# A change to a kernel

A Trainium2 kernel in Tile. Each change is traced through the code before it is run; then its result is given, and at the end why.

## The inputs

From the reference program:

~~~python
D_MODEL = 2048
BATCH = 1
SEQ = 512
DEPTH = 1
PLE_DIM = 256
SG_HEADS = 4
SG_HEAD_DIM = 128
SG_WIDTH = SG_HEADS * SG_HEAD_DIM
SG_CHUNK = 128
SC_GROUPS = 4
SC_GROUP_DIM = 128
SC_WIDTH = SC_GROUPS * SC_GROUP_DIM
SC_KERNEL = 3
GDN_HEADS = 8
GDN_HEAD_DIM = 128
GDN_WIDTH = GDN_HEADS * GDN_HEAD_DIM
GDN_CONV = 4
GDN_CHUNK = 64
MIX_WIDTH = SG_WIDTH + SC_WIDTH + GDN_WIDTH
D_FF = 4 * D_MODEL
EPS = 1e-6
IN_SIZES = (2 * SG_WIDTH, 3 * SC_WIDTH, 3 * GDN_WIDTH, GDN_WIDTH, GDN_HEADS, GDN_HEADS)
IN_COLS = int(sum(IN_SIZES))
IN_SPLITS = [int(s) for s in np.cumsum(IN_SIZES)[:-1]]
kernel_name = "hybrid_sgu_shortconv_gdn_block"
_first_inputs = setup_inputs
_narrow_inputs = setup_inputs
~~~

The reference program's inputs, by name, type and shape:

~~~text
x: float32 [1, 512, 2048]
p: float32 [1, 1, 512, 256]
norm_mix: float32 [1, 2048]
w_in: float32 [1, 2048, 6672]
sg_ln_g: float32 [1, 512]
sg_ln_b: float32 [1, 512]
sg_w: float32 [1, 4, 128, 128]
sg_b: float32 [1, 4, 128]
sc_conv: float32 [1, 3, 512]
gdn_conv: float32 [1, 4, 3072]
gdn_a_log: float32 [1, 8]
gdn_dt_bias: float32 [1, 8]
gdn_norm: float32 [1, 128]
out_norm_a: float32 [1, 512]
out_norm_b: float32 [1, 512]
w_o: float32 [1, 2048, 2048]
norm_ffn: float32 [1, 2048]
w_ff1: float32 [1, 2048, 8192]
w_ff2: float32 [1, 8192, 2048]
norm_ple: float32 [1, 2048]
w_ple_gate: float32 [1, 2048, 2048]
w_ple_proj: float32 [1, 256, 2048]
norm_final: float32 [2048]
~~~

## The kernel

This version passes the check below. Parts that the changes do not touch are left out, as marked.

~~~python
from contextlib import ExitStack
import numpy as np
import concourse.bass as bass
import concourse.tile as tile
from concourse import mybir
from concourse.masks import make_identity
from concourse._compat import with_exitstack
F32 = mybir.dt.float32
F32R = mybir.dt.float32r
U8 = mybir.dt.uint8
AF = mybir.ActivationFunctionType
ALU = mybir.AluOpType
AX = mybir.AxisListType
PSUM = bass.MemoryType.PSUM
P = 128
S = 512
NT = S // P
D = 2048
KD = D // P
DFF = 8192
H = 8
# ... lines 22 to 28 stand in the diff
    low = np.zeros((P, P), np.float32)
    for l in range(NLEV):
        b = 1 << l
        low[((i // (2 * b)) == (j // (2 * b))) & ((i & b) != 0) & ((j & b) == 0)] = l + 1
    return low
@with_exitstack
def hybrid_block(ctx: ExitStack, tc: tile.TileContext, x, p, norm_mix, w_in, sg_ln_g, sg_ln_b, sg_w,
                 sg_b, sc_conv, gdn_conv, gdn_a_log, gdn_dt_bias, gdn_norm, out_norm_a, out_norm_b,
                 w_o, norm_ffn, w_ff1, w_ff2, norm_ple, w_ple_gate, w_ple_proj, norm_final,
# ... lines 38 to 40 left out
    norm_mix, w_in, sg_ln_g, sg_ln_b, sg_w, sg_b = (a[0] for a in (norm_mix, w_in, sg_ln_g, sg_ln_b, sg_w, sg_b))
    sc_conv, gdn_conv = sc_conv[0], gdn_conv[0]
    w_o, w_ff1, w_ff2, w_ple_gate, w_ple_proj = (a[0] for a in (w_o, w_ff1, w_ff2, w_ple_gate, w_ple_proj))
    out = out[0]
    const = ctx.enter_context(tc.tile_pool(name="const", bufs=1))
    dram = ctx.enter_context(tc.tile_pool(name="dram", bufs=1, space=bass.MemoryType.DRAM))
    r1 = ctx.enter_context(tc.tile_pool(name="r1", bufs=1))
    r2 = ctx.enter_context(tc.tile_pool(name="r2", bufs=2))
    wst = ctx.enter_context(tc.tile_pool(name="wst", bufs=3))
    small = ctx.enter_context(tc.tile_pool(name="small", bufs=2))
    xt = [r2.tile([P, 2, D], F32, name="r2") for _ in range(2)]
    with tc.high_priority():
        for tt in range(NT):
            nc.sync.dma_start(xt[tt // 2][:, tt % 2], x[tt * P:(tt + 1) * P])
    ident = const.tile([P, P], F32, name="ident")
    make_identity(nc, ident)
    ones = const.tile([P, P], F32, name="ones")
    nc.vector.memset(ones, 1.0)
    triu = const.tile([P, P], F32, name="triu")
    strict = const.tile([P, P], F32, name="strict")
    nc.gpsimd.affine_select(triu, ones, pattern=[[1, P]], compare_op=ALU.is_ge, fill=0.0, base=0,
                            channel_multiplier=-1)
    nc.gpsimd.affine_select(strict, ones, pattern=[[-1, P]], compare_op=ALU.is_gt, fill=0.0, base=0,
                            channel_multiplier=1)
# ... lines 65 to 76 left out
    for nm, src in (("gcw", gdn_conv.rearrange("j (g q) -> (j g) q", q=P)),
                    ("scw", sc_conv.rearrange("j (g q) -> (j g) q", q=P)),
                    ("ona", out_norm_a.rearrange("o (g q) -> (o g) q", q=P)),
                    ("onb", out_norm_b.rearrange("o (g q) -> (o g) q", q=P)),
                    ("gno", gdn_norm), ("sgb", sg_b)):
# ... lines 82 to 90 left out
    def rstd(dst, ssq, n, count):
        ms = small.tile([P, n], F32, name="rs_ms")
        nc.vector.tensor_scalar(ms, ssq, 1.0 / count, EPS, ALU.mult, ALU.add)
        nc.gpsimd.tensor_tensor(dst, ms, mhalf[:, :n], ALU.pow)
    def bc(ap, n):
        return ap.unsqueeze(2).broadcast_to([ap.shape[0], ap.shape[1], n])
    def mid(ap, n):
        return ap.unsqueeze(1).broadcast_to([ap.shape[0], n, ap.shape[1]])
    def wload(shape, parts, dst=None):
        n = int(np.prod(shape))
        def view(t):
            t = t[:, :n]
            if len(shape) == 2:
                return t.rearrange("q (a b) -> q a b", a=shape[0])
            return t.rearrange("q (a b c) -> q a b c", a=shape[0], b=shape[1])
        raw = wst.tile([P, 1024], F32, name="wraw", bufs=2)
        if dst is None:
            dst = view(wst.tile([P, 1024], F32R, name="wh")), view(wst.tile([P, 1024], F32R, name="wl"))
        rv = view(raw)
        with tc.high_priority(offset=2000):
            for sel, src in parts:
                nc.sync.dma_start(sel(rv), src)
            nc.scalar.copy(dst[0], rv)
            nc.vector.tensor_tensor(dst[1], rv, dst[0].bitcast(F32), ALU.subtract)
        return dst
    def seg_parts(wdram, segs, k0, kc):
        parts = []
        o = 0
        for c0, c in segs:
            parts.append((lambda v, o=o, c=c: v[:, :, o:o + c],
# ... lines 121 to 126 stand in the diff
        nc.tensor.matmul(ps, al, bh, start=False, stop=stop)
    def split(dh, dl, src, scale=None):
        if scale is None:
            nc.scalar.copy(dh, src)
            nc.vector.tensor_tensor(dl, src, dh.bitcast(F32), ALU.subtract)
        else:
            nc.scalar.activation(dh, src, AF.Copy, scale=scale)
            nc.vector.scalar_tensor_tensor(dl, src, scale, dh.bitcast(F32), ALU.mult, ALU.subtract)
    def transpose_split(pool, tag, src, th, tl, kt, tt):
        ps = pool.tile([P, 4, P], F32, name=tag)
# ... lines 137 to 143 stand in the diff
    nc.tensor.transpose(ps[:, :nrows], rows[:nrows], ident[:nrows, :nrows])
    ccol = const.tile([P, P], F32, name="ccol")
    nc.vector.tensor_copy(ccol[:, :nrows], ps[:, :nrows])
    def cslice(nm):
        r0, n = cols[nm]
        return ccol[:, r0:r0 + n]
    ona, onb, gno, sgb = (cslice(nm) for nm in ("ona", "onb", "gno", "sgb"))
    scw = cslice("scw").rearrange("q (j g) -> q j g", j=3)
    gcw = cslice("gcw").rearrange("q (j g) -> q j g", j=4)
    XH = r1.tile([P, KD, S], F32R, name="XH")
# ... lines 154 to 168 stand in the diff
            for a in range(kc):
                k = k0 + a
                for b in range(nb):
                    ps = psums[b]
# ... lines 173 to 178 stand in the diff
                    for b, c in enumerate(cols)]
        return src
    def token_outer(wdram, segs, xh, xl, nk, kc, pool, tags, name, evac):
        n = sum(c for _, c in segs)
        rh = pool.tile([P, nk, n], F32R, name=tags[0])
        rl = pool.tile([P, nk, n], F32R, name=tags[1])
        for k0 in range(0, nk, kc):
            wload((kc, n), seg_parts(wdram, segs, k0, kc), dst=(rh[:, k0:k0 + kc], rl[:, k0:k0 + kc]))
        for tt in range(NT):
            ps = name()
# ... lines 189 to 196 stand in the diff
    uvg = uvp.tile([P, NT, 1024], F32, name="uvg")
    def gelu(tt, ps, o, n):
        nc.scalar.activation(uvg[:, tt, o:o + n], ps[:, :n], AF.Gelu_apprx_tanh)
    xctx = ExitStack()
    xp = xctx.enter_context(tc.tile_pool(name="xp", bufs=1))
    scr = xp.tile([P, 2, D], F32, name="scr")
    gm = scr[:, 0]
    with tc.high_priority():
        nc.scalar.dma_start(gm, norm_mix.unsqueeze(0).broadcast_to([P, D]))
    for tt in range(NT):
        xv = xt[tt // 2][:, tt % 2]
        ssq = small.tile([P, 1], F32, name="xssq")
        nc.scalar.activation(scr[:, 1], xv, AF.Square, accum_out=ssq)
        rs = small.tile([P, 1], F32, name="xrs")
        rstd(rs, ssq, 1, D)
        nc.vector.scalar_tensor_tensor(xv, xv, rs, gm, ALU.mult, ALU.mult)
        for k in range(0, KD, 4):
            transpose_split(pg, "g", xv[:, k * P:(k + 4) * P], XH, XL, k, tt)
    with tc.tile_pool(name="w0", bufs=1) as w0:
        def evac0(tt, ps):
            nc.vector.tensor_copy(ab[:, tt], ps[:, 292:308])
            gelu(tt, ps, 0, 292)
# ... lines 219 to 292 stand in the diff
        nc.scalar.activation(t2, bv, AF.Exp, scale=-1.0)
        nc.scalar.activation(nea, alog, AF.Exp)
        nc.vector.tensor_scalar(t2, t2, 1.0, None, ALU.add)
        nc.vector.reciprocal(beta, t2)
        nc.vector.tensor_scalar(t2, t1, 1.0, None, ALU.add)
        nc.scalar.activation(g, t2, AF.Ln)
        nc.vector.tensor_scalar(t2, t2, -1.0, None, ALU.add)
        nc.vector.tensor_scalar(m8, t2, 0.0, None, ALU.is_equal)
        nc.vector.tensor_scalar(t3, t2, 1e-30, None, ALU.max)
        nc.vector.reciprocal(t3, t3)
        nc.vector.tensor_tensor(g, g, t1, ALU.mult)
        nc.vector.tensor_tensor(g, g, t3, ALU.mult)
# ... lines 305 to 310 stand in the diff
        nc.tensor.matmul(ps[:, 1], strict, gf, start=True, stop=True)
# ... lines 312 to 347 stand in the diff
                nc.tensor.transpose(ps[:, n], src[:, n * P:(n + 1) * P], ident)
            return ps
        def back(src):
            return to_token(src.rearrange("q a b -> q (a b)"))
        def ssq_of(src, nm, junk=None):
            r = gd.tile([P, NT], F32, name=nm, bufs=2)
            for n in range(NT):
# ... lines 355 to 367 stand in the diff
            kps = to_token(f["k"])
            kt = gd.tile([P, NT, P], F32, name="kt", bufs=2)
            nc.scalar.copy(kt, kps)
            kss = ssq_of(kps, "kss")
            krs = gd.tile([P, NT], F32, name="krs", bufs=2)
            rstd(krs, kss, NT, 1.0)
            br = gd.tile([P, NT], F32, name="br", bufs=2)
# ... lines 375 to 384 stand in the diff
            AT = gd.tile([P, NT, P], F32, name="AT", bufs=2)
            nc.vector.scalar_tensor_tensor(AT, ps, -1.0, dec, ALU.mult, ALU.mult)
            nc.sync.dma_start(mats(atd[h]), AT)
# ... lines 388 to 402 stand in the diff
            rstd(qrs, qss, NT, 1.0)
            nc.vector.tensor_scalar(qrs, qrs, float(P) ** -0.5, None, ALU.mult)
            tb = gd.tile([nb, BASE, BASE], F32, name="tb")
            nc.gpsimd.tensor_copy(tb, eyeb)
            for j in range(BASE - 1):
                m = BASE - 1 - j
                pr = gd.tile([nb, BASE, BASE], F32, name="tbp", bufs=2)
                nc.vector.tensor_tensor(pr[:, :m, :j + 1], blk[:, j, j + 1:].unsqueeze(2).broadcast_to([nb, m, j + 1]),
# ... lines 411 to 421 stand in the diff
            nc.vector.tensor_tensor(etr, e3[:, 1, :, h], krs, ALU.mult)
            eg, el = e3[:, 0, :, h], e3[:, 2, :, h]
# ... lines 424 to 445 stand in the diff
                    w = gd.tile([P, P], F32, name="w")
# ... lines 447 to 452 stand in the diff
                nc.scalar.copy(vw, ps)
# ... lines 454 to 459 stand in the diff
                    if n:
                        nc.vector.scalar_tensor_tensor(st2, st, el[:, n:n + 1], ps, ALU.mult, ALU.add)
                    else:
                        nc.vector.tensor_copy(st2, ps)
                if n:
                    ps = pg.tile([P, P], F32, name="g")
                    nc.tensor.matmul(ps, qs, st, start=True, stop=True)
                    nc.scalar.activation(o[:, n], ps, AF.Copy, scale=eg[:, n:n + 1])
                ps = pg.tile([P, P], F32, name="g")
                nc.tensor.matmul(ps, inT[:, n], vw, start=True, stop=True)
                if n:
                    nc.vector.tensor_tensor(o[:, n], o[:, n], ps, ALU.add)
                else:
                    nc.vector.tensor_copy(o[:, n], ps)
                if n < NT - 1:
                    st = st2
            oss = ssq_of(o, "oss", junk=gd.tile([P, NT, P], F32, name="pr"))
            cc = gd.tile([P, NT], F32, name="cc", bufs=2)
            nc.vector.tensor_tensor(cc, qrs, qrs, ALU.mult)
            nc.vector.tensor_tensor(cc, cc, oss, ALU.mult)
            ors = gd.tile([P, NT], F32, name="ors", bufs=2)
# ... lines 481 to 533 stand in the diff
        return hc
    def grow(src, c):
# ... lines 536 to 547 stand in the diff
        r = res.tile([P, NT], F32, name=nm)
# ... lines 549 to 579 stand in the diff
                split(hidH[:, gq * 4 + b], hidL[:, gq * 4 + b], ps[b])
        last = ch == NCH - 1
        if last:
# ... lines 583 to 629 stand in the diff
_OUTS = [((1, 512, 2048), 'float32')]
def kernel(**inputs):
    import concourse.bacc as bacc
    from concourse.bass_utils import run_bass_kernel_spmd
    nc = bacc.Bacc("TRN2", target_bir_lowering=False, num_devices=1)
    arrays, args = {}, []
    named = [(n, np.ascontiguousarray(inputs[n])) for n in _INS] + [("lev_masks", block_levels())]
    for name, a in named:
        arrays[f"in_{name}_dram"] = a
        args.append(nc.dram_tensor(f"in_{name}_dram", a.shape, mybir.dt.from_np(a.dtype), kind="ExternalInput").ap())
    for i, (shape, dtype) in enumerate(_OUTS):
        args.append(nc.dram_tensor(f"out_{i}_dram", shape, mybir.dt.from_np(np.dtype(dtype)), kind="ExternalOutput").ap())
# ... lines 642 to 645 left out
~~~

## The check

Each version is built for the chip and then run in the instruction-level simulator with its race detector on. The run must end, and the outputs must be finite and agree with the reference within bounds. A version can fail by a data race, a semaphore race, a deadlock, NaN or inf, wrong values, a read of memory that it has not written, or a refusal by the build. The simulator fills memory that was never written with NaN and refuses most reads of bytes that still belong to an earlier tile. Tile gives a tile its slot at its first write; tiles of one tag take their slots in the order in which the code first writes them, while other ready work may be reordered; a deadlock over slots is found when the kernel is built.

## Change 1, to the kernel above

~~~diff
--- before.py
+++ after.py
@@ -22,7 +22,9 @@
 EPS = 1e-6
 SG0, SC0, QKV0, Z0, AB0 = 0, 1024, 2560, 5632, 6656
 NLEV = 7
+WAIT = 6
 BASE = 16
+PUMP = 2
 def block_levels():
     i = np.arange(P)[:, None]
     j = np.arange(P)[None, :]
@@ -121,6 +123,21 @@
                           wdram[k0 * P:(k0 + kc) * P, c0:c0 + c].rearrange("(a q) c -> q a c", q=P)))
             o += c
         return parts
+    bg = []
+    count = [0]
+    def pump():
+        for gen in list(bg):
+            try:
+                next(gen)
+            except StopIteration:
+                bg.remove(gen)
+    def drain():
+        while bg:
+            pump()
+    def tick():
+        count[0] += 1
+        if count[0] % PUMP == 0:
+            pump()
     def mm3(ps, ah, al, bh, bl, start, stop):
         nc.tensor.matmul(ps, ah, bh, start=start, stop=False)
         nc.tensor.matmul(ps, ah, bl, start=False, stop=False)
@@ -137,7 +154,7 @@
         for q in range(4):
             nc.tensor.transpose(ps[:, q], src[:, q * P:(q + 1) * P], ident)
         split(th[:, kt:kt + 4, tt * P:(tt + 1) * P], tl[:, kt:kt + 4, tt * P:(tt + 1) * P], ps)
-    pp = ExitStack()
+    pp = ctx
     pd = pp.enter_context(tc.tile_pool(name="pd", bufs=4, space=PSUM))
     pg = pp.enter_context(tc.tile_pool(name="pg", bufs=4, space=PSUM))
     ps = pg.tile([P, P], F32, name="g")
@@ -154,15 +171,18 @@
     XL = r1.tile([P, KD, S], F32R, name="XL")
     def mix(k):
         return mixH[k // 8][:, k % 8], mixL[k // 8][:, k % 8]
-    def token_major(wdram, segs, xh, xl, nk, psums, kc, sel=lambda k: k):
+    def token_major(wdram, segs, xh, xl, nk, psums, kc, order=None):
         n = sum(c for _, c in segs)
-        for k0 in range(0, nk, kc):
+        order = order or range(0, nk, kc)
+        for i, k0 in enumerate(order):
             wh, wl = wload((kc, n), seg_parts(wdram, segs, k0, kc))
             for a in range(kc):
                 k = k0 + a
                 for tt in range(NT):
                     ts = slice(tt * P, (tt + 1) * P)
-                    mm3(psums[tt][:, :n], xh(k)[:, ts], xl(k)[:, ts], wh[:, a], wl[:, a], k == 0, k == nk - 1)
+                    mm3(psums[tt][:, :n], xh(k)[:, ts], xl(k)[:, ts], wh[:, a], wl[:, a],
+                        i == 0 and a == 0, i == len(order) - 1 and a == kc - 1)
+                    tick()
     def feature_major(src, nb, nk, kc, psums):
         for k0 in range(0, nk, kc):
             wh, wl = wload((kc, nb, P), src(k0, kc))
@@ -173,6 +193,7 @@
                     nc.tensor.matmul(ps, wh[:, a, b], XH[:, k], start=k == 0, stop=False)
                     nc.tensor.matmul(ps, wl[:, a, b], XH[:, k], start=False, stop=False)
                     nc.tensor.matmul(ps, wh[:, a, b], XL[:, k], start=False, stop=k == nk - 1)
+                    tick()
     def col_blocks(w, cols):
         def src(k0, kc):
             return [(lambda v, b=b: v[:, :, b], w[k0 * P:(k0 + kc) * P, c:c + P].rearrange("(a q) c -> q a c", q=P))
@@ -189,8 +210,10 @@
             ts = slice(tt * P, (tt + 1) * P)
             for k in range(nk):
                 mm3(ps[:, :n], xh(k)[:, ts], xl(k)[:, ts], rh[:, k], rl[:, k], k == 0, k == nk - 1)
+                tick()
             evac(tt, ps)
-    gs = pp.enter_context(tc.tile_pool(name="gs", bufs=1))
+    gsp = tc.tile_pool(name="gs", bufs=1, side="right")
+    gs = gsp.__enter__()
     ab = gs.tile([P, NT, 16], F32, name="ab")
     sgctx = ExitStack()
     uvp = sgctx.enter_context(tc.tile_pool(name="uvp", bufs=1))
@@ -219,74 +242,30 @@
         token_outer(w_in, [(0, 292), (AB0, 16)], lambda k: XH[:, k], lambda k: XL[:, k], KD, 2, w0,
                     ("w0h", "w0l"), lambda: pd.tile([P, 512], F32, name="d"), evac0)
     xctx.close()
-    with tc.tile_pool(name="sg", bufs=1) as sg:
-        lng = sg.tile([P, 512], F32, name="lng")
-        nc.scalar.dma_start(lng, sg_ln_g.unsqueeze(0).broadcast_to([P, 512]))
-        lnb = sg.tile([P, 512], F32, name="lnb")
-        nc.scalar.dma_start(lnb, sg_ln_b.unsqueeze(0).broadcast_to([P, 512]))
-        sw = sg.tile([P, 4, P], F32, name="sw")
-        nc.scalar.dma_start(sw, sg_w.rearrange("h t s -> t h s"))
-        swps = pg.tile([P, 4, P], F32, name="g")
-        for h in range(4):
-            nc.tensor.transpose(swps[:, h], sw[:, h], ident)
-        swT = sg.tile([P, 4, P], F32, name="swT")
-        nc.vector.tensor_tensor(swT, swps, mid(triu, 4), ALU.mult)
-        mixH = [r2.tile([P, 8, S], F32R, name="r2")]
-        mixL = [r2.tile([P, 8, S], F32R, name="r2")]
-        for o in (292, 658):
-            ps = [pd.tile([P, 512], F32, name="d") for _ in range(NT)]
-            token_major(w_in, [(o, 366)], lambda k: XH[:, k], lambda k: XL[:, k], KD, ps, 2)
-            for tt in range(NT):
-                gelu(tt, ps[tt], o, 366)
-        vn = sg.tile([P, NT, 512], F32, name="vn")
-        for tt in range(NT):
-            v = uvg[:, tt, 512:].rearrange("q (h d) -> q h d", h=4)
-            mu = sg.tile([P, 4], F32, name="mu", bufs=2)
-            nc.vector.tensor_reduce(mu, v, AX.X, ALU.add)
-            nc.vector.tensor_scalar(mu, mu, 1.0 / P, None, ALU.mult)
-            vc = vn[:, tt].rearrange("q (h d) -> q h d", h=4)
-            nc.vector.tensor_tensor(vc, v, bc(mu, P), ALU.subtract)
-            sq = sg.tile([P, 4, P], F32, name="sgsq", bufs=2)
-            nc.scalar.activation(sq, vc, AF.Square)
-            var = sg.tile([P, 4], F32, name="var", bufs=2)
-            nc.vector.tensor_reduce(var, sq, AX.X, ALU.add)
-            rs = sg.tile([P, 4], F32, name="sgrs", bufs=2)
-            rstd(rs, var, 4, P)
-            nc.vector.tensor_tensor(vc, vc, bc(rs, P), ALU.mult)
-            nc.vector.tensor_tensor(vn[:, tt], vn[:, tt], lng, ALU.mult)
-            nc.vector.tensor_tensor(vn[:, tt], vn[:, tt], lnb, ALU.add)
-        for h in range(4):
-            hs = slice(h * P, (h + 1) * P)
-            ps = pg.tile([P, NT, P], F32, name="g")
-            nc.tensor.matmul(ps, swT[:, h], vn[:, :, hs], start=True, stop=True)
-            ya = sg.tile([P, NT, P], F32, name="ya", bufs=2)
-            nc.vector.scalar_tensor_tensor(ya, ps, sgb[:, h:h + 1], uvg[:, :, hs], ALU.add, ALU.mult)
-            sq = sg.tile([P, 4, P], F32, name="sgsq", bufs=2)
-            nc.scalar.activation(sq, ya, AF.Square)
-            var = sg.tile([P, 4], F32, name="var", bufs=2)
-            nc.vector.tensor_reduce(var, sq, AX.X, ALU.add)
-            rs = sg.tile([P, 4], F32, name="sgrs", bufs=2)
-            rstd(rs, var, 4, P)
-            nc.vector.tensor_tensor(ya, ya, bc(rs, P), ALU.mult)
-            ps = pg.tile([P, NT, P], F32, name="g")
-            for tt in range(NT):
-                nc.tensor.transpose(ps[:, tt], ya[:, tt], ident)
-            mh, ml = mix(h)
-            split(mh, ml, ps.rearrange("q a b -> q (a b)"), ona[:, h:h + 1])
-    sgctx.close()
-    mixd = [dram.tile([P, S], F32, name=f"mix{h}") for h in range(H)]
-    with tc.tile_pool(name="gd", bufs=1) as gd:
-        av, bv = ab[:, :, 0:8], ab[:, :, 8:16]
-        g = gs.tile([P, NT, H], F32, name="gg")
-        beta = gs.tile([P, NT, H], F32, name="beta")
-        e3 = gs.tile([P, 3, NT, H], F32, name="e3")
-        nbe = gs.tile([P, NT, H], F32, name="nbe")
-        sp = gs.tile([P, NT, H], F32, name="sp")
-        t1 = gs.tile([P, NT, H], F32, name="t1")
-        t2 = gs.tile([P, NT, H], F32, name="t2")
-        t3 = gs.tile([P, NT, H], F32, name="t3")
-        m8 = gs.tile([P, NT, H], U8, name="m8")
-        nea = gs.tile([P, H], F32, name="nea")
+    def mats(t):
+        return t.rearrange("(n j) i -> j n i", n=NT)[:P]
+    def diag(t):
+        v = t[:]
+        return bass.AP(tensor=v.tensor, offset=v.offset, ap=[[BASE * (P + 1), NT * P // BASE], [P, BASE], [1, BASE]])
+    av, bv = ab[:, :, 0:8], ab[:, :, 8:16]
+    g = gs.tile([P, NT, H], F32, name="gg")
+    beta = gs.tile([P, NT, H], F32, name="beta")
+    e3 = gs.tile([P, 3, NT, H], F32, name="e3")
+    nbe = gs.tile([P, NT, H], F32, name="nbe")
+    sp = gs.tile([P, NT, H], F32, name="sp")
+    t1 = gs.tile([P, NT, H], F32, name="t1")
+    t2 = gs.tile([P, NT, H], F32, name="t2")
+    t3 = gs.tile([P, NT, H], F32, name="t3")
+    m8 = gs.tile([P, NT, H], U8, name="m8")
+    nea = gs.tile([P, H], F32, name="nea")
+    decd = [dram.tile([P, NT * P], F32, name=f"dec{h}") for h in range(H)]
+    atd = [dram.tile([NT * (P + 1), P], F32, name=f"at{h}") for h in range(H)]
+    td = [dram.tile([NT * (P + 1), P], F32, name=f"td{h}") for h in range(H)]
+    eyeb = gs.tile([NT * P // BASE, BASE, BASE], F32, name="eyeb")
+    nc.vector.memset(eyeb, 0.0)
+    for i in range(BASE):
+        nc.vector.memset(eyeb[:, i, i:i + 1], 1.0)
+    def prep():
         nc.vector.tensor_tensor(sp, av, mid(dtb, NT), ALU.add)
         nc.scalar.activation(t1, sp, AF.Abs)
         nc.scalar.activation(t1, t1, AF.Exp, scale=-1.0)
@@ -305,6 +284,8 @@
         nc.vector.copy_predicated(g, m8, t1)
         nc.vector.scalar_tensor_tensor(g, sp, 0.0, g, ALU.max, ALU.add)
         nc.vector.scalar_tensor_tensor(g, g, -1.0, mid(nea, NT), ALU.mult, ALU.mult)
+        for _ in range(8):
+            yield
         ps = pg.tile([P, 3, NT * H], F32, name="g")
         gf = g.rearrange("q a b -> q (a b)")
         nc.tensor.matmul(ps[:, 0], triu, gf, start=True, stop=True)
@@ -312,36 +293,93 @@
         nc.tensor.matmul(ps[:, 2], ones, gf, start=True, stop=True)
         nc.scalar.activation(e3.rearrange("q a b c -> q a (b c)"), ps, AF.Exp)
         nc.vector.scalar_tensor_tensor(nbe, beta, -1.0, e3[:, 0], ALU.mult, ALU.mult)
+        zero = sg.tile([P, NT, P], F32, name="de", bufs=2)
+        nc.gpsimd.memset(zero, 0.0)
+        for h in range(H):
+            nc.sync.dma_start(mats(td[h]), zero)
+        for h in range(H):
+            gmask = sg.tile([P, NT, P], F32, name="gmk", bufs=2)
+            nc.gpsimd.tensor_tensor(gmask, mid(triu, NT), bc(g[:, :, h], P), ALU.mult)
+            yield
+            yield
+            ps = pg.tile([P, NT, P], F32, name="g")
+            nc.tensor.matmul(ps, strict, gmask, start=True, stop=True)
+            dec = sg.tile([P, NT, P], F32, name="de", bufs=2)
+            nc.scalar.activation(dec, ps, AF.Exp)
+            nc.gpsimd.tensor_tensor(dec, dec, mid(triu, NT), ALU.mult)
+            nc.sync.dma_start(decd[h], dec.rearrange("q a b -> q (a b)"))
+            yield
+    sg = sgctx.enter_context(tc.tile_pool(name="sg", bufs=1))
+    if True:
+        lng = sg.tile([P, 512], F32, name="lng")
+        nc.scalar.dma_start(lng, sg_ln_g.unsqueeze(0).broadcast_to([P, 512]))
+        lnb = sg.tile([P, 512], F32, name="lnb")
+        nc.scalar.dma_start(lnb, sg_ln_b.unsqueeze(0).broadcast_to([P, 512]))
+        sw = sg.tile([P, 4, P], F32, name="sw")
+        nc.scalar.dma_start(sw, sg_w.rearrange("h t s -> t h s"))
+        swps = pg.tile([P, 4, P], F32, name="g")
+        for h in range(4):
+            nc.tensor.transpose(swps[:, h], sw[:, h], ident)
+        swT = sg.tile([P, 4, P], F32, name="swT")
+        nc.vector.tensor_tensor(swT, swps, mid(triu, 4), ALU.mult)
+        mixH = [r2.tile([P, 8, S], F32R, name="r2")]
+        mixL = [r2.tile([P, 8, S], F32R, name="r2")]
+        bg.append(prep())
+        for o in (292, 658):
+            ps = [pd.tile([P, 512], F32, name="d") for _ in range(NT)]
+            token_major(w_in, [(o, 366)], lambda k: XH[:, k], lambda k: XL[:, k], KD, ps, 2)
+            for tt in range(NT):
+                gelu(tt, ps[tt], o, 366)
+    def sgu():
+        vn = sg.tile([P, NT, 512], F32, name="vn")
+        for tt in range(NT):
+            v = uvg[:, tt, 512:].rearrange("q (h d) -> q h d", h=4)
+            mu = sg.tile([P, 4], F32, name="mu", bufs=2)
+            nc.vector.tensor_reduce(mu, v, AX.X, ALU.add)
+            nc.vector.tensor_scalar(mu, mu, 1.0 / P, None, ALU.mult)
+            vc = vn[:, tt].rearrange("q (h d) -> q h d", h=4)
+            nc.vector.tensor_tensor(vc, v, bc(mu, P), ALU.subtract)
+            sq = sg.tile([P, 4, P], F32, name="sgsq", bufs=2)
+            nc.scalar.activation(sq, vc, AF.Square)
+            var = sg.tile([P, 4], F32, name="var", bufs=2)
+            nc.vector.tensor_reduce(var, sq, AX.X, ALU.add)
+            rs = sg.tile([P, 4], F32, name="sgrs", bufs=2)
+            rstd(rs, var, 4, P)
+            nc.vector.tensor_tensor(vc, vc, bc(rs, P), ALU.mult)
+            nc.vector.tensor_tensor(vn[:, tt], vn[:, tt], lng, ALU.mult)
+            nc.vector.tensor_tensor(vn[:, tt], vn[:, tt], lnb, ALU.add)
+            yield
+            yield
+        for h in range(4):
+            hs = slice(h * P, (h + 1) * P)
+            yield
+            ps = pg.tile([P, NT, P], F32, name="g")
+            nc.tensor.matmul(ps, swT[:, h], vn[:, :, hs], start=True, stop=True)
+            ya = sg.tile([P, NT, P], F32, name="ya", bufs=2)
+            nc.vector.scalar_tensor_tensor(ya, ps, sgb[:, h:h + 1], uvg[:, :, hs], ALU.add, ALU.mult)
+            sq = sg.tile([P, 4, P], F32, name="sgsq", bufs=2)
+            nc.scalar.activation(sq, ya, AF.Square)
+            var = sg.tile([P, 4], F32, name="var", bufs=2)
+            nc.vector.tensor_reduce(var, sq, AX.X, ALU.add)
+            rs = sg.tile([P, 4], F32, name="sgrs", bufs=2)
+            rstd(rs, var, 4, P)
+            nc.vector.tensor_tensor(ya, ya, bc(rs, P), ALU.mult)
+            yield
+            yield
+            yield
+            ps = pg.tile([P, NT, P], F32, name="g")
+            for tt in range(NT):
+                nc.tensor.transpose(ps[:, tt], ya[:, tt], ident)
+            mh, ml = mix(h)
+            split(mh, ml, ps.rearrange("q a b -> q (a b)"), ona[:, h:h + 1])
+    mixd = [dram.tile([P, S], F32, name=f"mix{h}") for h in range(H)]
+    gctx = ExitStack()
+    if True:
         def conv(dst, src, taps, n, c):
             nc.scalar.activation(dst, src, AF.Copy, scale=taps[:, n - 1, c:c + 1])
             for j in range(1, n):
                 nc.vector.scalar_tensor_tensor(dst[:, j:], src[:, :S - j], taps[:, n - 1 - j, c:c + 1], dst[:, j:],
                                                ALU.mult, ALU.add)
-        def mats(t):
-            return t.rearrange("(n j) i -> j n i", n=NT)[:P]
-        def diag(t):
-            v = t[:]
-            return bass.AP(tensor=v.tensor, offset=v.offset, ap=[[BASE * (P + 1), NT * P // BASE], [P, BASE], [1, BASE]])
-        decd = [dram.tile([P, NT * P], F32, name=f"dec{h}") for h in range(H)]
-        atd = [dram.tile([NT * (P + 1), P], F32, name=f"at{h}") for h in range(H)]
-        td = [dram.tile([NT * (P + 1), P], F32, name=f"td{h}") for h in range(H)]
-        zero = gd.tile([P, NT, P], F32, name="T")
-        nc.gpsimd.memset(zero, 0.0)
-        for h in range(H):
-            nc.sync.dma_start(mats(td[h]), zero)
-        eyeb = gs.tile([NT * P // BASE, BASE, BASE], F32, name="eyeb")
-        nc.vector.memset(eyeb, 0.0)
-        for i in range(BASE):
-            nc.vector.memset(eyeb[:, i, i:i + 1], 1.0)
-        for h in range(H):
-            gmask = gd.tile([P, NT, P], F32, name="tmp", bufs=2)
-            nc.gpsimd.tensor_tensor(gmask, mid(triu, NT), bc(g[:, :, h], P), ALU.mult)
-            ps = pg.tile([P, NT, P], F32, name="g")
-            nc.tensor.matmul(ps, strict, gmask, start=True, stop=True)
-            dec = gd.tile([P, NT, P], F32, name="dec", bufs=2)
-            nc.scalar.activation(dec, ps, AF.Exp)
-            nc.gpsimd.tensor_tensor(dec, dec, mid(triu, NT), ALU.mult)
-            nc.sync.dma_start(decd[h], dec.rearrange("q a b -> q (a b)"))
         def to_token(src):
             ps = pg.tile([P, NT, P], F32, name="g")
             for n in range(NT):
@@ -355,13 +393,16 @@
                 nc.scalar.activation(src[:, n] if junk is None else junk[:, n], src[:, n], AF.Square,
                                      accum_out=r[:, n:n + 1])
             return r
-        def gdn1(h, psq, psk, psv):
-            f = {}
-            for nm, ps, c in (("k", psk, 8 + h), ("q", psq, h), ("v", psv, 16 + h)):
-                a = gd.tile([P, S], F32, name="f" + nm, bufs=1 if nm == "v" else 2)
-                conv(a, ps, gcw, 4, c)
-                nc.scalar.activation(a, a, AF.Silu)
-                f[nm] = a
+        def front(c, nm, ps):
+            a = gd.tile([P, S], F32, name="f" + nm, bufs=1 if nm == "v" else 2)
+            conv(a, ps, gcw, 4, c["h"] + {"q": 0, "k": 8, "v": 16}[nm])
+            nc.scalar.activation(a, a, AF.Silu)
+            c[nm] = a
+        def gate_z(c, ps):
+            c["z"] = gd.tile([P, S], F32, name="zs", bufs=2)
+            nc.scalar.activation(c["z"], ps, AF.Silu)
+        def gdn(c):
+            h, f = c["h"], c
             bt = beta[:, :, h]
             dec = gd.tile([P, NT, P], F32, name="dec", bufs=2)
             nc.sync.dma_start(dec.rearrange("q a b -> q (a b)"), decd[h])
@@ -375,10 +416,12 @@
             nc.vector.tensor_tensor(br, bt, krs, ALU.mult)
             kb = gd.tile([P, NT, P], F32, name="tmp", bufs=2)
             nc.vector.tensor_tensor(kb, kt, bc(br, P), ALU.mult)
+            yield
             ps = back(kb)
             kbT = gd.tile([P, NT, P], F32, name="tmp", bufs=2)
             nc.scalar.copy(kbT, ps)
             nc.vector.tensor_tensor(dec, dec, bc(krs, P), ALU.mult)
+            yield
             ps = pg.tile([P, NT, P], F32, name="g")
             for n in range(NT):
                 nc.tensor.matmul(ps[:, n], f["k"][:, n * P:(n + 1) * P], kbT[:, n], start=True, stop=True)
@@ -388,15 +431,20 @@
             nb = NT * P // BASE
             blk = gd.tile([nb, BASE, BASE], F32, name="blk")
             nc.sync.dma_start(blk, diag(atd[h]))
+            yield
             ps = pg.tile([P, NT, P], F32, name="g")
             for n in range(NT):
                 nc.tensor.matmul(ps[:, n], f["k"][:, n * P:(n + 1) * P], f["q"][:, n * P:(n + 1) * P],
                                  start=True, stop=True)
             inT = gd.tile([P, NT, P], F32, name="inT", bufs=2)
             nc.vector.tensor_tensor(inT, ps, dec, ALU.mult)
+            yield
+            while "v" not in f:
+                yield
             ps = to_token(f["v"])
             vb = gd.tile([P, NT, P], F32, name="vb", bufs=2)
             nc.vector.tensor_tensor(vb, ps, bc(bt, P), ALU.mult)
+            yield
             ps = to_token(f["q"])
             qss = ssq_of(ps, "qss")
             qrs = gd.tile([P, NT], F32, name="qrs", bufs=2)
@@ -411,11 +459,10 @@
                                         tb[:, j, :j + 1].unsqueeze(1).broadcast_to([nb, m, j + 1]), ALU.mult)
                 nc.vector.tensor_tensor(tb[:, j + 1:, :j + 1], tb[:, j + 1:, :j + 1], pr[:, :m, :j + 1], ALU.add)
             nc.sync.dma_start(diag(td[h]), tb)
-            return dict(f, h=h, kt=kt, krs=krs, qrs=qrs, AT=AT, inT=inT, vb=vb)
-        def gdn2(c, psz):
-            h, kt, krs, qrs, AT, inT, vb = (c[n] for n in ("h", "kt", "krs", "qrs", "AT", "inT", "vb"))
-            zs = gd.tile([P, S], F32, name="zs")
-            nc.scalar.activation(zs, psz, AF.Silu)
+            for _ in range(WAIT):
+                yield
+            while h and not done[h - 1]:
+                yield
             nber = gd.tile([P, NT], F32, name="nber", bufs=2)
             nc.vector.tensor_tensor(nber, nbe[:, :, h], krs, ALU.mult)
             etr = gd.tile([P, NT], F32, name="etr", bufs=2)
@@ -424,22 +471,28 @@
             T = gd.tile([P, NT, P], F32, name="T")
             nc.sync.dma_start(T, mats(td[h]))
             U = gd.tile([P, NT, P], F32, name="U")
+            yield
+            yield
             nc.scalar.copy(U, back(T))
             for l in range(BASE.bit_length() - 1, NLEV):
+                yield
                 ps = pg.tile([P, NT, P], F32, name="g")
                 for n in range(NT):
                     nc.tensor.matmul(ps[:, n], AT[:, n], T[:, n], start=True, stop=True)
                 pr = gd.tile([P, NT, P], F32, name="pr")
                 nc.scalar.copy(pr, ps)
+                yield
                 ps = pg.tile([P, NT, P], F32, name="g")
                 for n in range(NT):
                     nc.tensor.matmul(ps[:, n], U[:, n], pr[:, n], start=True, stop=True)
                 nc.vector.copy_predicated(T, mid(lev[:, l - 4], NT), ps)
+                yield
                 nc.scalar.copy(U, back(T))
             o = gd.tile([P, NT, P], F32, name="o")
             st = None
             for n in range(NT):
-                ks, qs = c["k"][:, n * P:(n + 1) * P], c["q"][:, n * P:(n + 1) * P]
+                ks, qs = f["k"][:, n * P:(n + 1) * P], f["q"][:, n * P:(n + 1) * P]
+                yield
                 if n:
                     ps = pg.tile([P, P], F32, name="g")
                     nc.tensor.matmul(ps, ks, st, start=True, stop=True)
@@ -447,6 +500,7 @@
                     nc.vector.scalar_tensor_tensor(w, ps, nber[:, n:n + 1], vb[:, n], ALU.mult, ALU.add)
                 else:
                     w = vb[:, 0]
+                yield
                 ps = pg.tile([P, P], F32, name="g")
                 nc.tensor.matmul(ps, U[:, n], w, start=True, stop=True)
                 vw = gd.tile([P, P], F32, name="vw")
@@ -454,6 +508,7 @@
                 if n < NT - 1:
                     vt = gd.tile([P, P], F32, name="vt")
                     nc.vector.tensor_scalar(vt, ps, etr[:, n:n + 1], None, ALU.mult)
+                    yield
                     ps = pg.tile([P, P], F32, name="g")
                     nc.tensor.matmul(ps, kt[:, n], vt, start=True, stop=True)
                     st2 = gd.tile([P, P], F32, name="st", bufs=2)
@@ -481,53 +536,95 @@
             rstd(ors, cc, NT, P)
             nc.vector.tensor_tensor(ors, ors, qrs, ALU.mult)
             nc.vector.tensor_tensor(o, o, bc(ors, P), ALU.mult)
+            for _ in range(3):
+                yield
             ps = back(o)
+            zs = f["z"]
             nc.vector.scalar_tensor_tensor(zs, ps.rearrange("q a b -> q (a b)"), gno, zs, ALU.mult, ALU.mult)
             nc.sync.dma_start(mixd[h], zs)
+            done[h] = True
+        done = [False] * H
+        gd = None
         for h in range(H):
+            c = {"h": h}
             ps = [pd.tile([P, S], F32, name="d") for _ in range(2)]
+            if h == 0:
+                drain()
+                bg.append(sgu())
             feature_major(col_blocks(w_in, [QKV0 + 1024 + h * P, QKV0 + h * P]), 2, KD, 4, ps)
-            ps2 = [pd.tile([P, S], F32, name="d") for _ in range(2)]
-            feature_major(col_blocks(w_in, [QKV0 + 2048 + h * P, Z0 + h * P]), 2, KD, 4, ps2)
-            gdn2(gdn1(h, ps[1], ps[0], ps2[0]), ps2[1])
-        for gi in range(4):
-            ps = [pd.tile([P, S], F32, name="d") for _ in range(3)]
-            feature_major(col_blocks(w_in, [SC0 + 512 * i + gi * P for i in range(3)]), 3, KD, 2, ps)
-            gcs = gd.tile([P, S], F32, name="fq", bufs=2)
-            nc.scalar.copy(gcs, ps[1])
-            nc.vector.tensor_tensor(gcs, gcs, ps[2], ALU.mult)
-            y = gd.tile([P, S], F32, name="fq", bufs=2)
-            conv(y, gcs, scw, 3, gi)
+            if h == 0:
+                drain()
+                sgctx.close()
+                sct = tc.tile_pool(name="sct", bufs=1, side="right")
+                sc = sct.__enter__()
+                gd = gctx.enter_context(tc.tile_pool(name="gd", bufs=1))
+            while h > 1 and not done[h - 2]:
+                pump()
+            front(c, "k", ps[0])
+            front(c, "q", ps[1])
+            bg.append(gdn(c))
+            ps = [pd.tile([P, S], F32, name="d") for _ in range(2)]
+            feature_major(col_blocks(w_in, [QKV0 + 2048 + h * P, Z0 + h * P]), 2, KD, 4, ps)
+            front(c, "v", ps[0])
+            gate_z(c, ps[1])
+        def short_conv(gi, ps):
+            t = sc.tile([P, S], F32, name="st", bufs=2)
+            nc.scalar.copy(t, ps[1])
+            nc.vector.tensor_tensor(t, t, ps[2], ALU.mult)
+            y = sc.tile([P, S], F32, name="sy")
+            conv(y, t, scw, 3, gi)
             nc.vector.tensor_tensor(y, y, ps[0], ALU.mult)
-            sq = gd.tile([P, S], F32, name="fv")
+            sq = sc.tile([P, S], F32, name="st", bufs=2)
             nc.scalar.activation(sq, y, AF.Square)
+            for _ in range(4):
+                yield
             sps = pg.tile([P, S], F32, name="g")
             nc.tensor.matmul(sps, ones, sq, start=True, stop=True)
-            rs = gd.tile([P, S], F32, name="fq", bufs=2)
+            rs = sc.tile([P, S], F32, name="st", bufs=2)
             nc.scalar.activation(rs, sps, AF.Sqrt, bias=eps, scale=1.0 / P)
             nc.vector.reciprocal(rs, rs)
             nc.vector.tensor_tensor(y, y, rs, ALU.mult)
             mh, ml = mix(4 + gi)
             split(mh, ml, y, onb[:, gi:gi + 1])
-    pp.close()
-    pd = ctx.enter_context(tc.tile_pool(name="pe", bufs=8, space=PSUM))
-    res = ctx.enter_context(tc.tile_pool(name="res", bufs=1))
-    r2b = ctx.enter_context(tc.tile_pool(name="r2b", bufs=2))
-    mixH.append(r2b.tile([P, 8, S], F32R, name="r2"))
-    mixL.append(r2b.tile([P, 8, S], F32R, name="r2"))
-    for h in range(H):
-        mt = res.tile([P, S], F32, name="hg", bufs=2)
-        nc.sync.dma_start(mt, mixd[h])
-        split(*mix(8 + h), mt)
+        for gi in range(4):
+            ps = [pd.tile([P, S], F32, name="d") for _ in range(3)]
+            feature_major(col_blocks(w_in, [SC0 + 512 * i + gi * P for i in range(3)]), 3, KD, 2, ps)
+            if gi == 1:
+                drain()
+                gctx.close()
+                r2b = ctx.enter_context(tc.tile_pool(name="r2b", bufs=2))
+                res = ctx.enter_context(tc.tile_pool(name="res", bufs=1))
+                mixH.append(r2b.tile([P, 8, S], F32R, name="r2"))
+                mixL.append(r2b.tile([P, 8, S], F32R, name="r2"))
+                for h in range(H):
+                    mt = res.tile([P, S], F32, name="hg", bufs=2)
+                    nc.sync.dma_start(mt, mixd[h])
+                    split(*mix(8 + h), mt)
+            gen = short_conv(gi, ps)
+            next(gen)
+            bg.append(gen)
     hs = []
-    for tt in range(NT):
-        t = res.tile([P, D], F32, name=f"h{tt}")
-        nc.scalar.dma_start(t, x[tt * P:(tt + 1) * P])
-        hs.append(t)
+    def load_residual():
+        yield from ()
+        sct.__exit__(None, None, None)
+        gsp.__exit__(None, None, None)
+        hp = ctx.enter_context(tc.tile_pool(name="hp", bufs=1))
+        for tt in range(NT):
+            t = hp.tile([P, D], F32, name=f"h{tt}")
+            nc.scalar.dma_start(t, x[tt * P:(tt + 1) * P])
+            hs.append(t)
+    def chain(*gens):
+        for gen in gens:
+            yield from gen
+    last = bg.pop()
+    bg.append(chain(last, load_residual()))
     XH = r1.tile([P, KD, S], F32R, name="XH")
     XL = r1.tile([P, KD, S], F32R, name="XL")
-    def bank():
-        return pd.tile([P, 512], F32, name="d")
+    sets = [0]
+    def banks(n=NT):
+        pool, nm = ((pd, "d"), (pg, "g"))[sets[0] % 2]
+        sets[0] += 1
+        return [pool.tile([P, 512], F32, name=nm) for _ in range(n)], pool, nm
     def accumulate(tt, c, ps):
         hc = hs[tt][:, c * 512:(c + 1) * 512]
         nc.vector.tensor_tensor(hc, hc, ps, ALU.add)
@@ -536,12 +633,20 @@
         t = res.tile([P, 512], F32, name="gr")
         nc.scalar.dma_start(t, src[:, c * 512:(c + 1) * 512].broadcast_to([P, 512]))
         return t
-    def residual(tt, c, ps, ss, gr):
-        hc = accumulate(tt, c, ps)
-        nc.scalar.activation(ps, hc, AF.Square, accum_out=ss[:, tt, c:c + 1])
-        hg = res.tile([P, 512], F32, name="hg", bufs=2)
-        nc.gpsimd.tensor_tensor(hg, hc, gr, ALU.mult)
-        transpose_split(pd, "d", hg, XH, XL, c * 4, tt)
+    def residual(c, ps, pool, nm, ss, gr):
+        for tt in range(NT):
+            hc = accumulate(tt, c, ps[tt])
+            nc.scalar.activation(ps[tt], hc, AF.Square, accum_out=ss[:, tt, c:c + 1])
+        def rest():
+            hgs = {}
+            for tt in range(NT + 1):
+                if tt < NT:
+                    hgs[tt] = res.tile([P, 512], F32, name="hg", bufs=2)
+                    nc.vector.tensor_tensor(hgs[tt], hs[tt][:, c * 512:(c + 1) * 512], gr, ALU.mult)
+                if tt:
+                    transpose_split(pool, nm, hgs[tt - 1], XH, XL, c * 4, tt - 1)
+                yield
+        bg.append(rest())
     def rcols(ss, nm):
         s1 = res.tile([P, NT], F32, name=nm + "s")
         nc.vector.tensor_reduce(s1, ss, AX.X, ALU.add)
@@ -549,31 +654,40 @@
         rstd(r, s1, NT, D)
         return r
     ss = res.tile([P, NT, 4], F32, name="ss1")
+    pairs = [0, 2, 4, 8, 10, 12, 14, 6]
     for c in range(4):
-        ps = [bank() for _ in range(NT)]
-        token_major(w_o, [(c * 512, 512)], lambda k: mix(k)[0], lambda k: mix(k)[1], KD, ps, 2)
         gr = grow(norm_ffn, c)
-        for tt in range(NT):
-            residual(tt, c, ps[tt], ss, gr)
-    rf = rcols(ss, "rf")
+        ps, pool, nm = banks()
+        token_major(w_o, [(c * 512, 512)], lambda k: mix(k)[0], lambda k: mix(k)[1], KD, ps, 2, pairs)
+        if c == 0:
+            drain()
+        residual(c, ps, pool, nm, ss, gr)
     rb = res.tile([P, S], F32, name="rb")
-    diag = res.tile([P, NT, P], F32, name="hg", bufs=2)
-    nc.vector.tensor_tensor(diag, mid(ident, NT), bc(rf, P), ALU.mult)
-    ps = bank()
-    nc.tensor.matmul(ps, ones, diag, start=True, stop=True)
-    nc.scalar.copy(rb, ps)
-    ss = res.tile([P, NT, 4], F32, name="ss2")
-    XH0, XL0 = XH, XL
+    def scale_row():
+        rf = rcols(ss, "rf")
+        yield
+        dg = res.tile([P, NT, P], F32, name="hg", bufs=2)
+        nc.vector.tensor_tensor(dg, mid(ident, NT), bc(rf, P), ALU.mult)
+        yield
+        yield
+        ps = pg.tile([P, S], F32, name="g")
+        nc.tensor.matmul(ps, ones, dg, start=True, stop=True)
+        nc.scalar.copy(rb, ps)
+    last = bg.pop()
+    bg.append(chain(last, scale_row()))
+    ss2 = res.tile([P, NT, 4], F32, name="ss2")
     NCH = DFF // 1024
     for ch in range(NCH):
         hidH = r2.tile([P, 8, S], F32R, name="r2")
         hidL = r2b.tile([P, 8, S], F32R, name="r2")
         for gq in range(2):
-            ps = [bank() for _ in range(4)]
+            ps, pool, nm = banks()
             c0 = ch * 1024 + gq * 512
             def src(k0, kc):
                 return [(lambda v: v, w_ff1[k0 * P:(k0 + kc) * P, c0:c0 + 512].rearrange("(a q) (b c) -> q a b c", q=P, c=P))]
             feature_major(src, 4, KD, 2, ps)
+            if ch == 0 and gq == 0:
+                drain()
             for b in range(4):
                 nc.vector.scalar_tensor_tensor(ps[b], ps[b], 0.0, rb, ALU.max, ALU.mult)
                 nc.scalar.activation(ps[b], ps[b], AF.Square)
@@ -583,47 +697,77 @@
             XH = r1.tile([P, KD, S], F32R, name="XH")
             XL = r1.tile([P, KD, S], F32R, name="XL")
         for c in range(4):
-            ps = [bank() for _ in range(NT)]
+            gr = grow(norm_ple, c) if last else None
+            ps, pool, nm = banks()
             token_major(w_ff2[ch * 1024:(ch + 1) * 1024], [(c * 512, 512)], lambda k: hidH[:, k], lambda k: hidL[:, k], 8, ps, 2)
-            gr = grow(norm_ple, c) if last else None
-            for tt in range(NT):
-                if last:
-                    residual(tt, c, ps[tt], ss, gr)
-                else:
+            if last:
+                residual(c, ps, pool, nm, ss2, gr)
+            else:
+                for tt in range(NT):
                     accumulate(tt, c, ps[tt])
-    rp = rcols(ss, "rp")
-    ss = res.tile([P, NT, 4], F32, name="ss3")
-    pHL = r2.tile([P, 4, S], F32R, name="r2")
-    ptok = r2.tile([P, 4, D // 2], F32, name="r2")
-    gr = ptok[:, 1:3].rearrange("q a b -> q (a b)")
-    nc.scalar.dma_start(gr, norm_final.unsqueeze(0).broadcast_to([P, D]))
-    ptok = ptok[:, 0].rearrange("q (a b) -> q a b", a=NT)
-    nc.scalar.dma_start(ptok, p.rearrange("(a q) c -> q a c", q=P))
+    rp = res.tile([P, NT], F32, name="rp")
+    def scale_cols():
+        s1 = res.tile([P, NT], F32, name="rps")
+        nc.vector.tensor_reduce(s1, ss2, AX.X, ALU.add)
+        rstd(rp, s1, NT, D)
+        yield
+    bg.append(scale_cols())
+    ss = res.tile([P, NT, 5], F32, name="ss3")
+    pk = r2.tile([P, 8, S], F32R, name="r2")
+    pjs = r2b.tile([P, 2, NT, 512], F32, name="r2")
+    pH, pL = pk[:, 0:2], pk[:, 2:4]
+    pt, pool, nm = banks(2)
     for k in range(2):
-        ps = pd.tile([P, NT, P], F32, name="d")
+        ptok = res.tile([P, NT, P], F32, name="hg", bufs=2)
+        nc.scalar.dma_start(ptok, p.rearrange("(a q) c -> q a c", q=P)[:, :, k * P:(k + 1) * P])
+        ps = pt[k].rearrange("q (a b) -> q a b", a=NT)
         for tt in range(NT):
-            nc.tensor.transpose(ps[:, tt], ptok[:, tt, k * P:(k + 1) * P], ident)
-        split(pHL[:, k], pHL[:, 2 + k], ps.rearrange("q a b -> q (a b)"))
-    for c in range(4):
-        ps = [bank() for _ in range(NT)]
-        token_major(w_ple_proj, [(c * 512, 512)], lambda k: pHL[:, k], lambda k: pHL[:, 2 + k], 2, ps, 2)
-        pj = r2b.tile([P, NT, 512], F32, name="r2")
+            nc.tensor.transpose(ps[:, tt], ptok[:, tt], ident)
+        split(pH[:, k], pL[:, k], pt[k])
+    def ple(c):
+        ps, pool, nm = banks()
+        token_major(w_ple_proj, [(c * 512, 512)], lambda k: pH[:, k], lambda k: pL[:, k], 2, ps, 2)
         for tt in range(NT):
-            nc.scalar.copy(pj[:, tt], ps[tt])
-        ps = [bank() for _ in range(NT)]
-        token_major(w_ple_gate, [(c * 512, 512)], lambda k: XH[:, k], lambda k: XL[:, k], KD, ps, 2)
+            nc.scalar.copy(pjs[:, c % 2, tt], ps[tt])
+    def finish(tt, c0, n, i, ps, gr):
+        pj = pjs[:, (c0 // 512) % 2, tt, c0 % 512:c0 % 512 + n]
+        hc = hs[tt][:, c0:c0 + n]
+        nc.scalar.activation(ps[:, :n], ps[:, :n], AF.Sigmoid, scale=rp[:, tt:tt + 1])
+        nc.vector.tensor_tensor(pj, pj, ps[:, :n], ALU.mult)
+        nc.vector.tensor_tensor(hc, hc, pj, ALU.add)
+        nc.scalar.activation(ps[:, :n], hc, AF.Square, accum_out=ss[:, tt, i:i + 1])
+        nc.vector.tensor_tensor(hc, hc, gr[:, c0 % 512:c0 % 512 + n], ALU.mult)
+    xh, xl = lambda k: XH[:, k], lambda k: XL[:, k]
+    ple(0)
+    ple(1)
+    for c0, n, i in ((0, 512, 0), (512, 512, 1), (1024, 512, 2), (1536, 256, 3)):
+        if i in (1, 2):
+            ple(i + 1)
+        gr = grow(norm_final.unsqueeze(0), c0 // 512)
+        ps, pool, nm = banks()
+        token_major(w_ple_gate, [(c0, n)], xh, xl, KD, ps, 2 if n == 512 else 4)
         for tt in range(NT):
-            nc.scalar.activation(ps[tt], ps[tt], AF.Sigmoid, scale=rp[:, tt:tt + 1])
-            nc.vector.tensor_tensor(pj[:, tt], pj[:, tt], ps[tt], ALU.mult)
-            hc = accumulate(tt, c, pj[:, tt])
-            nc.scalar.activation(ps[tt], hc, AF.Square, accum_out=ss[:, tt, c:c + 1])
+            finish(tt, c0, n, i, ps[tt], gr)
+    drain()
+    rh = r2.tile([P, KD, 256], F32R, name="r2")
+    rl = r2b.tile([P, KD, 256], F32R, name="r2")
+    for k0 in range(0, KD, 4):
+        wload((4, 256), seg_parts(w_ple_gate, [(1792, 256)], k0, 4), dst=(rh[:, k0:k0 + 4], rl[:, k0:k0 + 4]))
+    ps, pool, nm = banks()
     for tt in range(NT):
+        ts = slice(tt * P, (tt + 1) * P)
+        for k in range(KD):
+            mm3(ps[tt][:, :256], xh(k)[:, ts], xl(k)[:, ts], rh[:, k], rl[:, k], k == 0, k == KD - 1)
+        finish(tt, 1792, 256, 4, ps[tt], gr)
         s1 = small.tile([P, 1], F32, name="fs")
         nc.vector.tensor_reduce(s1, ss[:, tt], AX.X, ALU.add)
-        r = small.tile([P, 1], F32, name="fr")
-        rstd(r, s1, 1, D)
-        nc.vector.scalar_tensor_tensor(hs[tt], hs[tt], r, gr, ALU.mult, ALU.mult)
-        nc.sync.dma_start(out[tt * P:(tt + 1) * P], hs[tt])
+        rr = small.tile([P, 1], F32, name="fr")
+        rstd(rr, s1, 1, D)
+        ht = hs[tt]
+        nc.scalar.activation(ht[:, :768], ht[:, :768], AF.Copy, scale=rr)
+        nc.sync.dma_start(out[tt * P:(tt + 1) * P, :768], ht[:, :768])
+        nc.vector.tensor_scalar(ht[:, 768:], ht[:, 768:], rr, None, ALU.mult)
+        nc.scalar.dma_start(out[tt * P:(tt + 1) * P, 768:], ht[:, 768:])
 _INS = ['x', 'p', 'norm_mix', 'w_in', 'sg_ln_g', 'sg_ln_b', 'sg_w', 'sg_b', 'sc_conv', 'gdn_conv',
         'gdn_a_log', 'gdn_dt_bias', 'gdn_norm', 'out_norm_a', 'out_norm_b', 'w_o', 'norm_ffn', 'w_ff1',
         'w_ff2', 'norm_ple', 'w_ple_gate', 'w_ple_proj', 'norm_final']
~~~

### Trace

1. Hunks in order.
 - Constants `WAIT`, `PUMP`.
 - `bg`, `pump`, `drain`, `tick`: generators emitted between matmuls.
 - `pp = ctx`: pools `pd` and `pg` keep 4 + 4 PSUM banks to the end.
 - `token_major` gains `order`, with new start/stop flags; ticks added in three loops.
 - `gs` moves to the right side.
 - `prep` and `sgu` become generators; zeros and decays move to `sg` tags `de` and `gmk`.
 - `gdn1`/`gdn2` become `front`, `gate_z`, `gdn`.
 - `short_conv` takes pool `sct` (`st`, `sy`).
 - `load_residual` opens `hp`; `banks` alternates `d` and `g`.
 - `residual` defers its transposes; `pairs`, `scale_row`, `scale_cols` are new.
 - The tail has `pk`, `pjs`, `ple`, `finish`, `rh`, `rl`, and a split store.

2. `token_major` flags. `i == 0 and a == 0` starts, `i == len(order) - 1 and a == kc - 1` stops. `pairs` = 0,2,4,8,10,12,14,6 covers k 0..15 once. For nk=2, kc=2 the order has one entry: k=0 starts, k=1 stops. Each group has its own 2 KiB bank, so the `first_mm` clearing that the Trainium skill describes for a whole bank touches no other group.

3. `prep`. It reads `ab`, fully written by `evac0` earlier. Two token_major calls give 2·64 ticks, 64 pumps; `prep` needs 8 + 8·3 yields, and `drain()` at `h == 0` closes it anyway. Tag `de` has 2 slots: `zero`, dec0, dec1 in zero's slot after its eight DMAs. Each `ps` is consumed before the next yield. `decd` and zeroed `td` are thus written before any `gdn` reads them.

4. `sgu`. It is appended after that drain, when both gelu passes have filled `uvg`. It is drained before `sgctx.close()`, and only then is `gd` opened. Names `sg` and `uvg` are still live while it runs.

5. `gdn`, head 0. The column order is K then Q; `ps[0]` goes to "k", `ps[1]` to "q": agreed. During the V/Z call, 32 ticks give 16 pumps: four yields, then `while "v" not in f`. `front(c, "v", …)` and `gate_z` follow with no tick between, so `f["z"]` exists before the tail reads it. Does a middle head overwrite a live tile? `fv` has one slot: head h+1 writes it 32 pumps after head h's v was set, and head h reads v within a couple of pumps. `blk`, `tb`, `tmp`, `tbp` belong to the first half, which ends in the next Q/K call, before `bg.append(gdn(c))` of h+1. `T`, `U`, `o`, `pr`, `w`, `vt` belong to the second half, serialised by `while h and not done[h - 1]`.

6. Two-slot tags `fk`, `fq`, `zs`, `kt`, `AT`, `inT`, `vb`: head h needs head h-2 finished. `while h > 1 and not done[h - 2]: pump()` emits that before `front`. The loop ends, since head h-2 has its v, and head h-3 finished one round earlier. Head 7 is closed by the drain at `gi == 1`, before `gctx.close()`.

7. Short conv. `next(gen)` emits through `sq`, so the three `d` banks are read at once. Generator gi finishes in call gi+1 (24 pumps against 5 needed), so `st` (2) and `sy` (1) never serve two generators. Generator 3 is popped and chained with `load_residual`.

8. Does w_o read `mix(7)` before it is emitted? In c=0 the pair 6,7 comes after 7·8 = 56 ticks, 28 pumps; generator 3 needs five. The other rows: 0 to 6 are complete, and 8..15 are split at `gi == 1` from `mixd`, after the drain. Reordering the pairs is what keeps this right.

9. `load_residual` exits `sct`, then `gs`: last opened first on the right. All their readers have been emitted. `hs` is filled before `residual` by `if c == 0: drain()`.

10. Slot cycle on `gr` (one slot)? `gr = grow(norm_ffn, c)` is traced before `rest(c-1)` reads the old `gr`. The new DMA must wait for those multiplies, but they depend on `hs`, old `gr` and `hg` slots, none on the new tile. The slot wait is not circular, since other ready work may go ahead of the blocked DMA.

11. `rest` in the w_o loop uses the previous bank set: c=0 d, c=1 g, c=2 d, c=3 g. `rest(3)` and `scale_row` use g while ff1's first group uses d. `feature_major` reads `XH[:, 12]` after 48 ticks, 24 pumps; rest(3) ends on its sixth pump. `rb` is drained before use. In `rest`, `hg` holds tt and tt-1: two slots, two live. `XH` is looked up late, but rebound at the last chunk only after the drain.

12. Last chunk: six sets per chunk, so c=3 is g; `banks(2)` is d; `ple(0)` is g. Here rest(3) allocates `g` while `ple(0)` holds four `g` banks between k=0 and k=1. The fifth `g` tile, written by a transpose, waits for a `ple(0)` bank. That bank needs the k=1 matmuls and `nc.scalar.copy(pjs…)`: their weights are already in the same `wload`, and none waits on rest(3). The matmuls can be scheduled ahead of the blocked transpose, so no cycle forms. `ptok` takes both `hg` slots before rest(3) starts (no tick there) and is consumed in its own loop.

13. rest(3) emits its last transpose in `ple(1)`, before the gate reads XH 12..15. `scale_cols` is a separate entry, so `rp` is emitted at the first pump in `ple(0)`; `ss2` was filled eagerly by `residual`. `pjs` halves: ple(2) overwrites half 0 after finish i=0; ple(3) overwrites half 1 after finish i=1; columns 1536 and 1792 both use half 1, offsets 0 and 256. `gr` is the fourth column block for both.

14. Final: `ss` has 5 columns, all written (i = 0..3, then 4). `rh` takes the slot of the last `hidH`, `rl` that of the last `hidL`; `pk` and `pjs` hold the others. The arithmetic h·gr·rr matches the old h·r·gr. ScalarE scales 768 columns, VectorE 1280, on disjoint slices of one SBUF tile with separate DMAs.

15. Space: the end phase holds r1 64, r2 32, `wst` 32, r2b 32, `hp` 32 KiB plus a small `res`, the same buffers as before. `gd` loses no room: about 53 KiB beside 128, 6 for `sct` and a few for `gs`. The `w0` phase has the same tiles as before, only `gs` on the other side; const's unseen lines are unchanged.

16. Weighing: no wrong order or stale read was found. The riskiest access is rest(3)'s `g` tile amid `ple(0)`; the single `wload` for k=0,1 plus the freedom to reorder closes it. The next riskiest, `mix(7)`, is closed by `pairs`. The forecast is a pass, with the remaining doubt on a slot deadlock in step 12 or 10.

Verdict before the run: it passes the check (chance of passing: 77 in 100).

### Result

The version passed the check.

## Why change 1 passed

A near version deadlocked:

~~~text
DeadlockException: Deadlock detected!
Tile gr_15781 (needed by I-15782, InstDMACopy from kernel.py::634) is waiting for a slot of tag 'gr' (without tag= or offset=, a tile's tag is its name) of pool 'res' (bufs=1); all of that tag's slots are held by gr_15647.
Tile d_7960 (needed by I-7961, InstMatmult from kernel.py::674) is waiting for a slot of tag 'd' (without tag= or offset=, a tile's tag is its name) of pool 'pd' (bufs=4); all of that tag's slots are held by d_7840, d_7841, d_7842, d_7843.
[cut]
~~~

From that version to this one:

~~~diff
--- before.py
+++ after.py
@@ -671,5 +671,5 @@
         yield
         yield
-        ps = pd.tile([P, S], F32, name="d")
+        ps = pg.tile([P, S], F32, name="g")
         nc.tensor.matmul(ps, ones, dg, start=True, stop=True)
         nc.scalar.copy(rb, ps)
~~~

The place most easily broken is `scale_row()`, which runs by pumps inside the first `feature_major` call of the FF1 loop. The `banks()` sets alternate: the four w_o columns take d, g, d, g, so the first FF1 group takes all four `d` slots. No bank of that group comes free before `nc.vector.scalar_tensor_tensor(ps[b], ps[b], 0.0, rb, ALU.max, ALU.mult)`, which reads `rb`. `rb` comes from `nc.scalar.copy(rb, ps)` in `scale_row`. `ps = pg.tile([P, S], F32, name="g")` takes its bank from the other pool, whose `g` banks come free without `rb`.

The near version wrote `pd.tile([P, S], F32, name="d")`. Its message names d_7960, first written by an InstMatmult, waiting while d_7840 to d_7843 hold all four slots. That is the `scale_row` matmul against the FF1 group: the matmul needs a bank, the banks need `rb`, and `rb` needs the matmul. The gr_15781 line is likely a later `grow` DMA stuck behind this cycle, its holder gr_15647 not yet read.

The rule comes from the message and the code: a tile needs a free slot of its tag, and at least one of that tag's slots must be free or come free without that tile. The build finds the cycle, so nothing reaches a chip.

The trace in hindsight. The forecast was right. Step 11 holds the deciding fact, "rest(3) and scale_row use g while ff1's first group uses d", but uses it only for order; it does not follow that the `d` banks wait for `rb`. Step 16 names other places as riskiest.

False, harmlessly: step 7, "24 pumps against 5 needed", and step 8, "generator 3 needs five": `next(gen)` takes the first of four yields, so four pumps finish it. Also false, harmlessly: step 8, "Reordering the pairs is what keeps this right", and step 16, which says that `mix(7)` is closed by `pairs`. In the plain order the pair 6,7 would come after 3·8 = 24 ticks, 12 pumps, still more than the four needed.

The pass settles the doubts left in steps 10 and 12: neither the one `gr` slot nor the fifth `g` tile during `ple(0)` made a slot cycle. Step 15 leans on const lines left out.

To carry over. When deferred work is emitted inside a matmul group that fills a PSUM tag, check whether emptying that group needs a result of the deferred work; if so, taking its tile from a tag whose slots come free without it avoids the cycle.
